# A change to a kernel

A Trainium2 kernel in Tile for eight cores. Each change is traced through the code before it is run; then its result is given, and at the end why.

## The inputs

From the reference program:

~~~python
D_MODEL = 1024
BATCH = 1
SEQ = 1024
DEPTH = 2
N_CONV_LAYERS = DEPTH // 2
N_ATTN_LAYERS = DEPTH - N_CONV_LAYERS
N_HEADS = 8
HEAD_DIM = D_MODEL // (2 * N_HEADS)
V_HEAD_DIM = 2 * HEAD_DIM
CONV_WIDTH = 31
FFN_CONV_WIDTH = 3
D_FF = ((8 * D_MODEL // 3 + 255) // 256) * 256
N_BUCKETS = 32
MAX_DISTANCE = 128
MAX_EXACT = N_BUCKETS // 2
Q_BLOCK = 128
EPS = 1e-6
kernel_name = "yoco_conformer_diffattn_hybrid"
_drawn_inputs = setup_float32
def setup_float32(seed: int = 0) -> dict:
    key = jax.random.key(0)
    ks = jax.random.split(key, 25)
    f32 = jnp.float32
    def nrm(k, shape, s):
        return jax.random.normal(k, shape, f32) * s
    D, F, H, A, Bn = D_MODEL, D_FF, N_HEADS, N_CONV_LAYERS, N_ATTN_LAYERS
    return {
        "x": nrm(ks[0], (BATCH, SEQ, D), 1.0),
        "c": nrm(ks[1], (BATCH, D), 1.0),
        "mod_w": nrm(ks[2], (DEPTH, D, 6 * D), D ** -0.5),
        "mod_b": nrm(ks[3], (DEPTH, 6 * D), 0.02),
        "norm_g": 1.0 + nrm(ks[4], (DEPTH, 4, D), 0.05),
        "cm_w1": nrm(ks[5], (A, D, 2 * D), D ** -0.5),
        "cm_b1": nrm(ks[6], (A, 2 * D), 0.02),
        "cm_dw": nrm(ks[7], (A, CONV_WIDTH, D), CONV_WIDTH ** -0.5),
        "cm_dwb": nrm(ks[8], (A, D), 0.02),
        "cm_ln_g": 1.0 + nrm(ks[9], (A, D), 0.05),
        "cm_ln_b": nrm(ks[10], (A, D), 0.02),
        "cm_w2": nrm(ks[11], (A, D, D), D ** -0.5),
        "cm_b2": nrm(ks[12], (A, D), 0.02),
        "kv_norm_g": 1.0 + nrm(ks[13], (D,), 0.05),
        "w_k": nrm(ks[14], (D, H * 2 * HEAD_DIM), D ** -0.5),
        "w_v": nrm(ks[15], (D, H * V_HEAD_DIM), D ** -0.5),
        "w_q": nrm(ks[16], (Bn, D, H * 2 * HEAD_DIM), D ** -0.5),
        "lam": nrm(ks[17], (Bn, 4, HEAD_DIM), 0.1),
        "subln_g": 1.0 + nrm(ks[18], (Bn, V_HEAD_DIM), 0.05),
        "w_o": nrm(ks[19], (Bn, H * V_HEAD_DIM, D), (H * V_HEAD_DIM) ** -0.5),
        "rel_bias": nrm(ks[20], (N_BUCKETS, H), 0.5),
        "ffn_w_in": nrm(ks[21], (DEPTH, D, 2 * F), D ** -0.5),
        "ffn_dw": nrm(ks[22], (DEPTH, FFN_CONV_WIDTH, 2 * F), FFN_CONV_WIDTH ** -0.5),
        "ffn_dwb": nrm(ks[23], (DEPTH, 2 * F), 0.02),
        "ffn_w_out": nrm(ks[24], (DEPTH, F, D), F ** -0.5),
    }
def setup_float32(seed=0):
    import zlib
    import numpy as np
    out = dict(_drawn_inputs(seed))
    spreads = {}
    factors = {'cm_b1': 4.677, 'cm_ln_b': 3.483, 'lam': 3.822, 'ffn_dwb': 3.51}
    for name, (base, spread) in spreads.items():
        noise = np.random.default_rng([zlib.crc32(name.encode()), seed]).standard_normal(out[name].shape)
        drawn = base * np.exp(spread * noise) if base else spread * noise
        out[name] = __import__('jax').numpy.asarray(drawn.astype(out[name].dtype))
    for name, factor in factors.items():
        out[name] = (out[name] * factor).astype(out[name].dtype)
    return out
def setup_inputs():
    return {k: jnp.asarray(v).astype(jnp.bfloat16) for k, v in setup_float32(0).items()}
~~~

## The kernel

This version passes the check below. Parts that the changes do not touch are left out, as marked.

~~~python
import math
import numpy as np
import concourse.bass as bass
from concourse import mybir
from concourse.libnrt import PhysicalAddress
from concourse.replica_groups import get_dma_mask_from_physical, logical_to_physical_core_id
BF = mybir.dt.bfloat16
I32 = mybir.dt.int32
F32 = mybir.dt.float32
ACTF = mybir.ActivationFunctionType
ALU = mybir.AluOpType
AX = mybir.AxisListType
D = 1024
S = 1024
KT = 8
P = 128
F = 2816
NJ = 22
EPS = 1e-6
GROUPS = [list(range(8))]
ALL = ("core_a", "core_b", "hbm")
def input_shard_spec():
    return {
        "x": (None, ALL, None),
        "c": (None, ALL),
        "mod_w": (None, ALL, None),
        "cm_dw": (None, None, ALL),
        "cm_dwb": (None, ALL),
        "w_k": (None, ALL),
        "w_v": (None, ALL),
        "w_q": (None, None, ALL),
        "rel_bias": (None, ALL),
    }
def _bucket(n):
    if n < 16:
        return n
    large = 16 + int(
        np.float32(np.log(np.float32(n) / np.float32(16)))
        / np.float32(math.log(128 / 16))
        * np.float32(16)
    )
    return min(large, 31)
def _bias_onehot():
    oh = np.zeros((32, 384), np.float32)
    mask = np.zeros((1, 384), np.float32)
    for m in range(384):
        n = 255 - m
        if n < 0:
            mask[0, m] = -1e30
        else:
            oh[_bucket(n), m] += 1.0
            oh[31, m] -= 1.0
    return oh, mask
def kernel(tc, ins, outs):
# ... lines 55 to 62 left out
    tscr = nc.dram_tensor("bias_scratch", [1, 384], BF)
    lam_init = 0.8 - 0.6 * math.exp(-0.3)
    pid = nc.partition_id()
    V = nc.vector
    A = nc.scalar
    G = nc.gpsimd
    PE = nc.tensor
    def act(out, in_, func, **kw):
        return A.activation(out, in_, func, **kw)
    with tc.sbuf_pool(name="const", bufs=1) as cp, tc.sbuf_pool(name="wts", bufs=1) as wp, tc.sbuf_pool(
        name="work", bufs=1
    ) as sp:
        conv_guard = tc.sbuf_pool(name="convp", bufs=1)
        cvp = conv_guard.__enter__()
        x_rows = sp.tile([P, D], BF, name="x_rows")
        nc.sync.dma_start(out=x_rows[:], in_=ins["x"][0, :, :])
        ident = cp.tile([P, P], BF, name="ident")
        A.dma_start(out=ident[:], in_=ident_d[:, :])
        c_col = cp.tile([P, 1], BF, name="c_col")
        A.dma_start(out=c_col[:], in_=ins["c"][0:1, :].rearrange("o p -> p o"))
        mw_et = wp.tile([P, 2048], BF, name="mw_e", tag="ffnw", bufs=12)
        mw_e = mw_et[:]
        nc.sync.dma_start(out=mw_e, in_=ins["mod_w"][0, :, 0:2048])
        vA = cp.tile([P, P], BF, name="vA")
        vB = cp.tile([P, P], BF, name="vB")
        vM = cp.tile([96, P], BF, name="vM")
        dwx = cp.tile([32, 4, 32], BF, name="dwx")
        V.memset(dwx[:, 0, :], 0.0)
        def rows(ap, n):
            return ap.rearrange("(r p) -> r p", p=P)
# ... lines 93 to 96 left out
        G.dma_start(out=vA[66:67, :], in_=ins["cm_dwb"][0:1, :])
# ... lines 98 to 101 left out
        w1x = wp.tile([P, 2, KT, 256], BF, name="w1x", tag="ffnw", bufs=12)
        w1, w1s = w1x[:, 0], w1x[:, 1]
        for h in range(2):
            nc.sync.dma_start(
                out=w1[:, :, h * P : (h + 1) * P],
                in_=ins["cm_w1"][0, :, bass.ds(pid * P + h * D, P)].rearrange("(k p) c -> p k c", p=P),
            )
        nc.sync.dma_start(
            out=vA[64:66, :], in_=ins["cm_b1"][0, :].rearrange("(h c) -> h c", h=2)[:, bass.ds(pid * P, P)]
        )
        ones = cp.tile([P, P], BF, name="ones")
        V.memset(ones[:], 1.0)
        onesf = cp.tile([1, P], F32, name="onesf")
        V.memset(onesf[:], 1.0)
        nhalf = cp.tile([P, 8], F32, name="nhalf")
        V.memset(nhalf[:], -0.5)
        identf = cp.tile([P, P], F32, name="identf")
        V.tensor_copy(identf[:], ident[:])
        def behind(ins, first):
            tc.add_manual_dep(
                ins.ins,
                first.ins.name,
                mybir.DependencyInfo(mybir.DependencyClass.NoSync, mybir.DependencyReason.DATA),
                reason="bank opener",
            )
        scr = cp.tile([8, 8], BF, name="gate_scr")
        def gate(src):
            gate.n += 1
            return nc.sync.dma_start(out=scr[gate.n : gate.n + 1, 0:2], in_=src)
        gate.n = -1
        def load(g, out, in_):
            d = nc.sync.dma_start(out=out, in_=in_)
            behind(d, g)
            return d
        win = [[None] * 11, [None] * 11]
        wout = [[None] * 6, [None] * 6]
        def ffn_load(gate, l, lo, hi, part=(0, 1)):
            last = gate
            for c in range(lo, hi):
                if c < 11:
                    t = win[l][c]
                    if t is None:
                        t = wp.tile([P, KT, 512], BF, name=f"win{l}_{c}", tag="ffnw", bufs=12)
# ... lines 145 to 151 left out
                else:
                    c -= 11
                    n = 4 if c < 5 else 2
                    t = wp.tile([P, 4, D], BF, name=f"wout{l}_{c}", tag="ffnw", bufs=12)
                    for kk in range(0, n, 2):
# ... lines 157 to 161 left out
                        )
                    wout[l][c] = t
            return last
        def bcast_collective(out, inp, pat, kind):
            with tc.collective(replica_groups=GROUPS, shared_outs=[out], sems=1) as cc:
                (recv,) = cc.sems
                inc = cc.remote_dma_broadcast_einops(out, inp, remote_sem=recv, **{kind: pat})
                cc.wait_inc(recv, inc, acquire=[out])
        grep = cp.tile([P, D], F32, name="grep")
        def gather(parts):
            with tc.collective(replica_groups=GROUPS, shared_outs=[p[0] for p in parts], sems=len(parts)) as cc:
                incs = [
                    cc.remote_dma_broadcast_einops(o, i, remote_sem=r, **{(k or ["repeat"])[0]: pat})
                    for (o, i, pat, *k), r in zip(parts, cc.sems)
                ]
                for p, n, r in zip(parts, incs, cc.sems):
                    cc.wait_inc(r, n, acquire=[p[0]])
        def rstd_col(ss, n, name):
            w = ss.shape[1]
            r = sp.tile([P, w], F32, name=f"r_{name}", tag="rc", bufs=4)
            V.tensor_scalar(r[:], ss, 1.0 / n, EPS, ALU.mult, ALU.add)
            return powhalf(r, w, name)
        def powhalf(r, w, name):
            y = sp.tile([P, w], F32, name=f"y_{name}", tag="ryc", bufs=4)
            powhalf.last = G.tensor_tensor(y[:], r[:], nhalf[:, 0:w], ALU.pow)
            return y
        def spread(dst, col):
            return PE.matmul(dst, col.broadcast_to([P, P]), identf[:], start=True, stop=True)
        def bc(ap2, n):
            return ap2.unsqueeze(1).broadcast_to([P, n, P])
        uT = cvp.tile([P, 31 + S], BF, name="uT")
        V.memset(uT[:, 0:31], 0.0)
        x4 = cvp.tile([P, 4, 1052], BF, name="x4")
        t4 = cvp.tile([P, 32, 32], BF, name="t4")
        with tc.psum_pool(name="psA", bufs=1) as pp:
            ssq = sp.tile([P, 1], F32, name="ssq")
            junk = sp.tile([P, D], BF, name="junk", tag="big", bufs=2)
            V.scalar_tensor_tensor(junk[:], x_rows[:], 1.0, x_rows[:], ALU.mult, ALU.mult, accum_out=ssq[:])
            xms0 = sp.tile([P, 1], F32, name="xms0")
            V.tensor_scalar(xms0[:], ssq[:], 1.0 / D, EPS, ALU.mult, ALU.add)
            rs0 = powhalf(xms0, 1, "x0")
            xn = sp.tile([P, D], BF, name="xn_rows", tag="big", bufs=2)
            xnT = sp.tile([P, KT, P], BF, name="xnT0", tag="xnT", bufs=2)
            for h in range(2):
                V.tensor_scalar(xn[:, h * 512 : (h + 1) * 512], x_rows[:, h * 512 : (h + 1) * 512], rs0[:, 0:1], None, ALU.mult)
                pt = pp.tile([P, 4, P], F32, name="pt", tag="a", bufs=4)
# ... lines 208 to 211 left out
            cact = cp.tile([P, 1], BF, name="cact")
            act(cact[:], c_col[:], ACTF.Silu)
            pm = pp.tile([P, 512], F32, name="pm_e", tag="b", bufs=2)
            for t in range(16):
                PE.matmul(pm[:, t : t + 1], mw_e[:, t * P : (t + 1) * P], cact[:], start=True, stop=True)
            mpe = cp.tile([P, 16], F32, name="mpe")
            V.tensor_copy(mpe[:], pm[:, 0:16])
            mge = cp.tile([P, 8, 16], F32, name="mge")
            xg = [sp.tile([P, 8, 2, P], BF, name=f"xg0_{h}", tag=f"xg{h}", bufs=1) for h in range(4)]
            gather(
                [(mge[:], mpe[:], "R p f -> S p R f")]
                + [(xg[h][:], xnT[:, 2 * h : 2 * h + 2, :], "R p k f -> S p R k f") for h in range(4)]
            )
            pv = pp.tile([P, 512], F32, name="pv", tag="b", bufs=2)
# ... lines 226 to 228 left out
            cA = cp.tile([P, 195], F32, name="cA")
            behind(V.tensor_copy(cA[:], pv[:, 0:195]), lastc)
            ng = lambda l, i: cA[:, (l * 4 + i) * 8 : (l * 4 + i) * 8 + 8]
            dwbc = cA[:, 66:67]
            mb = cA[:, 67:163]
            dcl = cA[:, 163:195]
            M = cp.tile([P, 96], F32, name="M")
            V.tensor_reduce(M[:, 0:16], mge[:].rearrange("p r t -> p t r"), AX.X, ALU.add)
            V.tensor_tensor(M[:, 0:16], M[:, 0:16], mb[:, 0:16], ALU.add)
            mv = lambda l, s: M[:, l * 48 + s * 8 : l * 48 + s * 8 + 8]
            Am0 = cp.tile([P, 8], F32, name="Am0")
            V.scalar_tensor_tensor(Am0[:], mv(0, 1), 1.0, ng(0, 0), ALU.add, ALU.mult)
            shb0 = cp.tile([P, 8], BF, name="shb0")
# ... lines 242 to 247 left out
            pb = pp.tile([P, 512], F32, name="pb", tag="b", bufs=2)
# ... lines 249 to 251 left out
            bab = cp.tile([P, 2], F32, name="bab")
            V.tensor_tensor(bab[:], pb[:, 0:2], cA[:, 64:66], ALU.add)
            hbg = cp.tile([P, 1], F32, name="hbg")
            hb = V.tensor_scalar(hbg[:], bab[:, 1:2], 0.5, None, ALU.mult)
            msk = cp.tile([P, 32], F32, name="msk")
# ... lines 257 to 265 left out
            wm = pp.tile([P, 512], F32, name="warm0", tag="a", bufs=4)
# ... lines 267 to 269 left out
            for h in range(4):
                for s in range(2):
                    for m in (1, 0):
                        if h == 0:
                            pu[s, m] = pp.tile([P, 512], F32, name=f"pu{s}{m}", tag="a", bufs=4)
                        for k in range(2):
                            kk = h * 2 + k
                            PE.matmul(
                                pu[s, m][:],
                                w1s[:, kk, m * P : (m + 1) * P],
                                xg[h][:, s * 4 : s * 4 + 4, k, :],
                                start=(kk == 0),
                                stop=(kk == 7),
                            )
            g1 = gate(xg[0][0:1, 0, 0, 0:2])
            lnb_rows = [("cm_ln_g", 0), ("cm_ln_b", 8)]
            mwr = wp.tile([P, 4096], BF, name="mwr", tag="ffnw", bufs=12)
# ... lines 287 to 292 left out
            anti = cp.tile([P, P], BF, name="anti")
            load(g1, anti[:], anti_d[:, :])
            oh = cp.tile([32, 384], BF, name="oh")
            load(g1, oh[:], oh_d[:, :])
            mrow = cp.tile([1, 384], F32, name="mrow")
            load(g1, mrow[:], mask_d[:, :])
            relc = cp.tile([32, 1], BF, name="relc")
            load(g1, relc[:], ins["rel_bias"][:, :])
            lamr = cp.tile([1, 256], BF, name="lamr")
            load(g1, lamr[:], ins["lam"][0:1, :, :].rearrange("o a b -> o (a b)"))
            b2row = cp.tile([1, D], BF, name="b2row")
            load(g1, b2row[:], ins["cm_b2"][0:1, :])
            vF = cp.tile([88, 4, P], BF, name="vF")
            load(g1, vF[:, 0:3, :], ins["ffn_dw"][:, :, :].rearrange("l t (j p) -> (l t j) p", p=P).rearrange("(i r) p -> r i p", r=88))
            load(g1, vF[:, 3, :], ins["ffn_dwb"][:, :].rearrange("l (j p) -> (l j) p", p=P))
            w2 = wp.tile([P, KT, D], BF, name="w2", tag="wo")
            def w2_load(g, k):
                load(g, w2[:, k : k + 2, :], ins["cm_w2"][0, k * P : (k + 2) * P, :].rearrange("(k p) c -> p k c", p=P))
# ... lines 311 to 313 left out
            cu = cvp.tile([P, S], BF, name="cu")
            for s in range(2):
                th = cvp.tile([P, 512], BF, name="th", tag="th", bufs=2)
                act(th[:], pu[s, 1][:], ACTF.Tanh, bias=hbg[:], scale=0.5)
                av = cvp.tile([P, 512], BF, name="av", tag="av", bufs=2)
                V.tensor_scalar(av[:], pu[s, 0][:], bab[:, 0:1], None, ALU.add)
                V.scalar_tensor_tensor(uT[:, 31 + s * 512 : 31 + (s + 1) * 512], th[:], 1.0, av[:], ALU.add, ALU.mult)
                lo, hi = (0, 540) if s == 0 else (540, 1052)
                for g in range(4):
                    for i in range(4):
                        dst = x4[i * 32 : (i + 1) * 32, g, lo:hi]
                        src = uT[g * 32 : (g + 1) * 32, lo + i : hi + i]
                        e = (g * 4 + i) % 16
                        if e in (3, 7, 11, 15):
                            act(dst, src, ACTF.Copy)
                        elif e in (1, 9):
                            G.tensor_copy(dst, src)
                        else:
                            V.tensor_copy(dst, src)
            pm2 = pp.tile([P, 512], F32, name="pm_r", tag="b", bufs=2)
            for t in range(32):
                PE.matmul(pm2[:, t : t + 1], mwr[:, t * P : (t + 1) * P], cact[:], start=True, stop=True)
            mpr = cp.tile([P, 32], F32, name="mpr")
            V.tensor_copy(mpr[:], pm2[:, 0:32])
            mgr = cp.tile([P, 8, 32], F32, name="mgr")
            for s in range(2):
                pcs = pp.tile([P, 512], F32, name=f"pc{s}", tag="b", bufs=2)
# ... lines 341 to 351 left out
            cg = sp.tile([P, KT, P], BF, name="cg", tag="xg0", bufs=1)
# ... lines 353 to 358 left out
            pf = pp.tile([P, 512], F32, name="pf", tag="b", bufs=2)
# ... lines 360 to 362 left out
            cF = cp.tile([P, 377], F32, name="cF")
            V.tensor_copy(cF[:], pf[:, 0:377])
            pbias = pp.tile([1, 384], F32, name="pbias", tag="b", bufs=2)
            PE.matmul(pbias[:], relc[:], oh[:], start=True, stop=True)
            trow = cp.tile([1, 384], BF, name="trow")
            V.tensor_tensor(trow[:], pbias[:], mrow[:], ALU.add)
            brev = cp.tile([P, 256], BF, name="brev")
            lp = cp.tile([1, 2, 64], F32, name="lp")
            lv = lamr[:].rearrange("o (a b c) -> o a b c", a=2, b=2)
            V.tensor_tensor(lp[:], lv[:, :, 0, :], lv[:, :, 1, :], ALU.mult)
            ls = cp.tile([1, 2], F32, name="ls")
            V.tensor_reduce(ls[:], lp[:], AX.X, ALU.add)
            lng, lnb, kvg, subg = (cF[:, 352:360], cF[:, 360:368], cF[:, 368:376], cF[:, 376:377])
            sqc = sp.tile([P, KT, P], BF, name="sqc", tag="big", bufs=2)
# ... lines 377 to 380 left out
            pst = pp.tile([P, 2], F32, name="pst", tag="b", bufs=2)
# ... lines 382 to 385 left out
            mo = cvp.tile([P, 2], F32, name="mo")
            V.tensor_scalar(mo[:, 0:1], pst[:, 0:1], 1.0 / D, None, ALU.mult)
            V.tensor_scalar(mo[:, 1:2], pst[:, 1:2], 1.0 / D, EPS, ALU.mult, ALU.add)
            var = cvp.tile([P, 1], F32, name="var")
            V.scalar_tensor_tensor(var[:], mo[:, 0:1], mo[:, 0:1], mo[:, 1:2], ALU.mult, ALU.subtract)
            V.tensor_scalar(var[:], var[:], -1.0, EPS, ALU.mult, ALU.max)
            lrs = powhalf(var, 1, "ln")
            ln_pow = powhalf.last
            mu = pp.tile([P, P], F32, name="mu", tag="a", bufs=4)[:]
            musp = spread(mu, mo[:, 0:1])
            wm = pp.tile([P, 512], F32, name="warm1", tag="a", bufs=4)
            for _ in range(8):
                behind(PE.matmul(wm[:, 0:P], ident[:], ones[:], start=True, stop=True), musp)
            lrb = pp.tile([P, P], F32, name="lrb", tag="a", bufs=4)[:]
# ... lines 400 to 402 left out
            ctr = sp.tile([P, KT, P], F32, name="ctr", tag="f32t", bufs=1)
            ctn = cvp.tile([P, KT, P], F32, name="ctn")
            act_u = sp.tile([P, KT, P], BF, name="act_u", tag="xg1", bufs=1)
            for h in range(2):
                ks = slice(h * 4, h * 4 + 4)
                V.tensor_tensor(ctr[:, ks, :], cg[:, ks, :], bc(mu, 4), ALU.subtract)
            for h in range(2):
                ks = slice(h * 4, h * 4 + 4)
                lctn = V.tensor_tensor(ctn[:, ks, :], ctr[:, ks, :], bc(lrb, 4), ALU.mult)
                for k in range(h * 4, h * 4 + 4):
                    act(act_u[:, k, :], ctn[:, k, :], ACTF.Silu, bias=lnb[:, k : k + 1], scale=lng[:, k : k + 1])
            Gm, Af, Gf = {}, {}, {}
            def gains(l, lo, src, first):
                w = src.shape[2]
                m = V.tensor_reduce(M[:, lo : lo + w], src.rearrange("p r t -> p t r"), AX.X, ALU.add)
                behind(m, first)
                V.tensor_tensor(M[:, lo : lo + w], M[:, lo : lo + w], mb[:, lo : lo + w], ALU.add)
                for dst, s, i in ((Gm, 2, 1), (Gf, 5, 3)):
                    dst[l] = cp.tile([P, 8], F32, name=f"G{s}_{l}")
                    V.tensor_tensor(dst[l][:], mv(l, s), ng(l, i), ALU.mult)
                Af[l] = cp.tile([P, 8], F32, name=f"Af_{l}")
                V.scalar_tensor_tensor(Af[l][:], mv(l, 4), 1.0, ng(l, 2), ALU.add, ALU.mult)
            gains(0, 16, mgr[:], lctn)
        conv_guard.__exit__(None, None, None)
        hg = [cp.tile([P, 9, 16], BF, name=f"hg{l}") for l in range(2)]
        for l in range(2):
            V.memset(hg[l][:, 0, :], 0.0)
        CH = ((0, 512), (512, 768), (768, 1024))
        def rowproj(pp, src, wt, nk, x, bias_row=None, outer=0, after_pe=None, hook=None):
            y = [pp.tile([P, 512], F32, name=f"yr{c}", tag="gv", bufs=4) for c in range(3)]
            yg = sp.tile([P, D], F32, name="yg", tag="f32t", bufs=1)
            jk = [sp.tile([P, D], BF, name=f"jk{i}", tag="big", bufs=2) for i in range(2)]
            st = sp.tile([P, 3, 3], F32, name="st", tag="rst", bufs=2)
            tot = sp.tile([P, 3], F32, name="tot", tag="rtot", bufs=2)
            def mm(k, c):
                lo, hi = CH[c]
                return PE.matmul(y[c][:, 0 : hi - lo], src(k), wt(k, lo, hi), start=(k == 0 and bias_row is None), stop=(k == nk - 1))
            if bias_row is not None:
                for c, (lo, hi) in enumerate(CH):
                    PE.matmul(y[c][:, 0 : hi - lo], ones[0:1, :], bias_row[:, lo:hi], start=True, stop=False)
            for k in range(outer):
                for c in range(3):
                    mm(k, c)
            la = lv = None
            def on_a(m):
                nonlocal la
                if la is not None:
                    behind(m, la)
                la = m
            def sg(c):
                lo, hi = CH[c]
                on_a(act(jk[0][:, lo:hi], yg[:, lo:hi], ACTF.Square, accum_out=st[:, c, 1:2]))
            for c, (lo, hi) in enumerate(CH):
                for k in range(outer, nk):
                    lp_ = mm(k, c)
                yc = y[c][:, 0 : hi - lo]
                on_a(act(jk[0][:, lo:hi], yc, ACTF.Square, accum_out=st[:, c, 0:1]))
                m = V.tensor_tensor(yg[:, lo:hi], yc, grep[:, lo:hi], ALU.mult)
                if lv is not None:
                    behind(m, lv)
                lv = V.scalar_tensor_tensor(
                    jk[1][:, lo:hi], yg[:, lo:hi], 2.0, x[:, lo:hi], ALU.mult, ALU.mult, accum_out=st[:, c, 2:3]
                )
                behind(lv, m)
                if c == 0:
                    sg(0)
                if c == 1:
                    G.tensor_tensor(tot[:, 0:1], st[:, 0, 0:1], st[:, 1, 0:1], ALU.add)
                    G.tensor_scalar(tot[:, 0:1], tot[:, 0:1], EPS * D, None, ALU.add)
            sg(1)
            sg(2)
            proj.last_act = la
            return yg, st, tot, lp_, la, lv
        def proj():
            pass
        def warm(pp, n, first, shape=[P, P], tag="gv"):
            w = pp.tile(shape, F32, name="warm", tag=tag, bufs=4)
            for _ in range(n):
                m = PE.matmul(w[:, 0:P], ident[:], ones[:], start=True, stop=True)
                behind(m, first)
            return m
        def gain_rows(pp, Gc, first, tag="st"):
            out = []
            for h in range(2):
                pg = pp.tile([P, 512], F32, name="pg", tag=tag, bufs=4)
                for j in range(4):
                    m = spread(pg[:, j * P : (j + 1) * P], Gc[:, h * 4 + j : h * 4 + j + 1])
                    if first is not None:
                        behind(m, first)
                out.append(pg)
            return out, m
        def stats(pr, xms, name):
            yg, st, tot, _, la, lv = pr
            r = sp.tile([P, 1], F32, name=f"r_{name}", tag="rc", bufs=4)
            m = G.tensor_scalar(r[:], st[:, 2, 0:1], tot[:, 0:1], 1.0 / D, ALU.add, ALU.mult)
            rs = powhalf(r, 1, name)
            if xms is None:
                return rs, None, lv
            bt = sp.tile([P, 2], F32, name=f"bt_{name}", tag="cf", bufs=2)
            behind(G.tensor_tensor(tot[:, 1:3], st[:, 0, 1:3], st[:, 1, 1:3], ALU.add), powhalf.last)
            G.tensor_tensor(bt[:], st[:, 2, 1:3], tot[:, 1:3], ALU.add)
            v = sp.tile([P, 1], F32, name=f"v_{name}", tag="vv1", bufs=2)
            G.tensor_scalar(v[:], bt[:, 0:1], rs[:], bt[:, 1:2], ALU.mult, ALU.add)
            G.tensor_scalar(v[:], v[:], rs[:], 1.0 / D, ALU.mult, ALU.mult)
            G.tensor_scalar(v[:], v[:], xms[:, 0:1], EPS, ALU.add, ALU.max)
            return rs, powhalf(v, 1, f"{name}2"), lv
        def residual(pp, pr, x, xms, name, filler):
            yg, st, tot, lp_, la, _ = pr
            rs, r2, lv = stats(pr, xms, name)
            lf = filler(lp_)
            xn = sp.tile([P, D], F32, name=f"x_{name}", tag="xr", bufs=2)
            xb = sp.tile([P, D], BF, name=f"xb_{name}", tag="big", bufs=2)
            pt = []
            for h in range(2):
                cs = slice(h * 512, h * 512 + 512)
                m = V.scalar_tensor_tensor(xn[:, cs], yg[:, cs], rs[:, 0:1], x[:, cs], ALU.mult, ALU.add)
                behind(m, lv)
                lv = m
            for h in range(2):
                cs = slice(h * 512, h * 512 + 512)
                if h == 0:
                    m = act(xb[:, cs], xn[:, cs], ACTF.Copy, scale=r2[:, 0:1])
                    behind(m, la)
                else:
                    m = V.tensor_scalar(xb[:, cs], xn[:, cs], r2[:, 0:1], None, ALU.mult)
                    behind(m, lv)
                    lv = m
                p = pp.tile([P, 4, P], F32, name="ptx", tag="st", bufs=4)
                for j in range(4):
                    lt = PE.matmul(p[:, j, :], xb[:, (h * 4 + j) * P : (h * 4 + j + 1) * P], ident[:], start=True, stop=True)
                    behind(lt, lf)
                pt.append(p)
            return xn, pt, lv, lt
        def mean_sq(x, name, first):
            jk = sp.tile([P, D], BF, name="jk2", tag="big", bufs=2)
            xm = sp.tile([P, 1], F32, name=f"xm_{name}", tag="xms", bufs=2)
            behind(act(jk[:], x[:], ACTF.Square, accum_out=xm[:]), first)
            m = G.tensor_scalar(xm[:], xm[:], 1.0 / D, EPS, ALU.mult, ALU.add)
            return xm
        def ffn(pp, l, pr, x, xms, parts):
            with tc.sbuf_pool(name=f"ffnp{l}", bufs=1, reuse_waits="tile") as fp:
                return ffn_body(pp, fp, l, pr, x, xms, parts)
        def ffn_body(pp, fp, l, pr, x, xms, parts):
            sh = mv(l, 3)
            ht = fp.tile([P, KT, 130], BF, name=f"ht{l}", tag="ht", bufs=1)
            hx = fp.tile([P, KT, 2], F32, name=f"hx{l}", tag="hx", bufs=1)
            hl = fp.tile([P, KT, 2], BF, name=f"hl{l}", tag="hl", bufs=1)
            pgs = []
            def filler(first):
                g, m = gain_rows(pp, Gf[l], warm(pp, 4, first))
                pgs.extend(g)
                return warm(pp, 12, m)
            x, pt, lv, lt = residual(pp, pr, x, xms, f"h{l}", filler)
            def sv(m):
                nonlocal lv
                behind(m, lv)
                lv = m
                return m
            col = lambda ap, n: ap.unsqueeze(2).broadcast_to([P, n, 2])
            for h in range(2):
                ks = slice(h * 4, h * 4 + 4)
                sv(V.tensor_tensor(hx[:, ks, :], pt[h][:, :, 126:128], col(Af[l][:, ks], 4), ALU.mult))
            sv(V.tensor_tensor(hl[:], hx[:], col(sh, 8), ALU.add))
            bcast_collective(hg[l][:, 1:9, :], hl[:].rearrange("p k t -> p (k t)"), "R p f -> S p R f", "repeat")
            for k in range(KT):
                src = pt[k // 4][:, k % 4, :]
                if k > 3:
                    sv(V.tensor_scalar(ht[:, k, 2:130], src, Af[l][:, k : k + 1], sh[:, k : k + 1], ALU.mult, ALU.add))
                else:
                    lht = act(ht[:, k, 2:130], src, ACTF.Identity, bias=sh[:, k : k + 1], scale=Af[l][:, k : k + 1])
            sv(V.tensor_copy(ht[:, :, 0:2], hg[l][:, bass.ds(pid, 1), :].rearrange("p o (k t) -> p (o k) t", t=2)))
            for h in range(2):
                la = act(grep[:, h * 512 : h * 512 + 512], pgs[h][:], ACTF.Copy)
# ... lines 576 to 579 left out
            u2 = fp.tile([P, NJ, P], BF, name=f"u2_{l}", tag="u2", bufs=1)
            dcol = lambda tap, j: cF[:, l * 132 + tap * 44 + j : l * 132 + tap * 44 + j + 1]
            bcol = lambda j: cF[:, 264 + l * 44 + j : 264 + l * 44 + j + 1]
            for j in range(NJ):
                c, o = j // 2, (j % 2) * P
                pu = pp.tile([P, 2, 130], F32, name="pgv", tag="gv", bufs=4)
# ... lines 586 to 590 left out
                tt = fp.tile([P, 2, P], F32, name="tt", tag="tt", bufs=3)
                for h in range(2):
                    jj = h * NJ + j
                    act(tt[:, h, :], pu[:, h, 2:130], ACTF.Identity, bias=bcol(jj), scale=dcol(2, jj))
                    V.scalar_tensor_tensor(tt[:, h, :], pu[:, h, 1:129], dcol(1, jj), tt[:, h, :], ALU.mult, ALU.add)
                    V.scalar_tensor_tensor(tt[:, h, :], pu[:, h, 0:128], dcol(0, jj), tt[:, h, :], ALU.mult, ALU.add)
                sg = fp.tile([P, P], F32, name="sg", tag="sg", bufs=3)
                act(sg[:], tt[:, 0, :], ACTF.Silu)
                G.tensor_tensor(u2[:, j, :], sg[:], tt[:, 1, :], ALU.mult)
            y = rowproj(pp, lambda k: u2[:, k, :], lambda k, lo, hi: wout[l][k // 4][:, k % 4, lo:hi], NJ, x, outer=16)
            if l == 1:
                return final(pp, fp, y, x)
            mw1 = [wp.tile([P, 4096 - 2048 * i], BF, name=f"mw1_{i}", tag="ffnw", bufs=12) for i in range(2)]
            for h in range(3):
                g3 = load(g3, mw1[h // 2][:, (h % 2) * 2048 : (h % 2 + 1) * 2048], ins["mod_w"][1, :, h * 2048 : (h + 1) * 2048])
            load(g3, tscr[:, :], trow[:])
            load(g3, brev[:], bass.AP(tscr, 0, [[1, P], [1, 256]]))
            mp1 = cp.tile([P, 48], F32, name="mp1")
            le = cp.tile([1, 2], F32, name="le")
            def hook(first):
                pm1 = pp.tile([P, 512], F32, name="pm_1", tag="st", bufs=4)
                first = warm(pp, 8, first)
                for t in range(48):
                    m = PE.matmul(pm1[:, t : t + 1], mw1[t // 32][:, (t % 32) * P : (t % 32 + 1) * P], cact[:], start=True, stop=True)
                    behind(m, first)
                c = act(mp1[:], pm1[:, 0:48], ACTF.Copy)
                behind(c, y[4])
                behind(act(le[:], ls[:], ACTF.Exp), c)
                return warm(pp, 26, m)
            xb = sp.tile([P, KT, P], BF, name="xb_a", tag="xnT", bufs=2)
            x, pt, lv, lt = residual(pp, y, x, xms, "fr0", hook)
            for i in range(4):
                ks = slice(2 * i, 2 * i + 2)
                src = pt[i // 2][:, (i % 2) * 2 : (i % 2) * 2 + 2, :]
                if i < 2:
                    proj.last_act = act(xb[:, ks, :], src, ACTF.Copy)
                else:
                    m = V.tensor_copy(xb[:, ks, :], src)
                    behind(m, lv)
                    lv = m
            warm(pp, 24, lt)
            return x, xb, lv, g3, mp1, le
        def final(pp, fp, pr, x):
            yg = pr[0]
            rs, _, lv = stats(pr, None, "fin")
            xo = fp.tile([P, 4, 256], BF, name="xo")
            fin = [sp.tile([P, 8, 256], BF, name=f"fin{h}", tag=f"xg{h}", bufs=1) for h in range(4)]
            for h in range(4):
                V.memset(fin[h][:], 0.0)
            for h in range(4):
                cs = slice(h * 256, h * 256 + 256)
                m = V.scalar_tensor_tensor(xo[:, h, :], yg[:, cs], rs[:, 0:1], x[:, cs], ALU.mult, ALU.add)
                behind(m, lv)
                lv = m
            with tc.collective(replica_groups=GROUPS, shared_outs=[f[:] for f in fin], sems=4) as cc:
                for arm in tc.SwitchCoreId([mybir.EngineType.Pool]):
                    rank = arm.logical % 8
                    node = arm.node_id_4
                    phys = lambda r: logical_to_physical_core_id(arm.logical - rank + r, node)
                    to = PhysicalAddress.from_phys(phys(0), node_id=node)
                    for h in range(4):
                        cc.remote_dma(
                            fin[h][:, rank, :],
                            xo[:, h, :],
                            remote_sem=cc.sems[h],
                            pid=to.pnc,
                            routing_id=to.rid,
                            dma_engine_mask=get_dma_mask_from_physical(phys(rank), to.phys),
                        )
                    if rank == 0:
                        inc = sum(bin(get_dma_mask_from_physical(phys(r), to.phys)).count("1") for r in range(8))
                        for h in range(4):
                            cc.wait_inc(cc.sems[h], inc, acquire=[fin[h][:]])
            for h in range(4):
                nc.sync.dma_start(
                    out=outs[0][0, :, h * 256 : (h + 1) * 256].rearrange("(r p) f -> p r f", p=P), in_=fin[h][:]
                )
        with tc.psum_pool(name="psB", bufs=1) as pp:
            pgs, _ = gain_rows(pp, Gm[0], None)
            for h in range(2):
                V.tensor_copy(grep[:, h * 512 : h * 512 + 512], pgs[h][:])
            y = rowproj(pp, lambda k: act_u[:, k, :], lambda k, lo, hi: w2[:, k, lo:hi], KT, x_rows, bias_row=b2row)
            x2, xb, xbl, g3, mp1, le = ffn(pp, 0, y, x_rows, xms0, 6)
            mg1 = cp.tile([P, 8, 48], F32, name="mg1")
            xg = [sp.tile([P, 8, 2, P], BF, name=f"xg1_{h}", tag=f"xg{h}", bufs=1) for h in range(4)]
            gather(
                [(mg1[:], mp1[:], "R p f -> S p R f")]
                + [(xg[h][:], xb[:, 2 * h : 2 * h + 2, :], "R p k f -> S p R k f") for h in range(4)]
            )
        wq = wp.tile([P, KT, P], BF, name="wq")
        wk = wp.tile([P, KT, P], BF, name="wk")
        wv = wp.tile([P, KT, P], BF, name="wv")
        for t, src in ((wk, ins["w_k"][:, :]), (wq, ins["w_q"][0, :, :]), (wv, ins["w_v"][:, :])):
            load(g3, t[:], src.rearrange("(k p) c -> p k c", p=P))
        at_guard = tc.sbuf_pool(name="attp", bufs=1, reuse_waits="tile")
        ap_ = at_guard.__enter__()
        g4 = gate(xb[0:1, 7, 0:2])
        wo = wp.tile([P, KT, D], BF, name="wo", tag="wo")
# ... lines 689 to 691 left out
        oT = ap_.tile([P, S], BF, name="oT")
        so = cp.tile([P, 1], F32, name="so")
        dsil = cp.tile([P, 1], F32, name="dsil")
        epsc = cp.tile([P, 1], F32, name="epsc")
        V.memset(epsc[:], EPS)
        oq = ap_.tile([P, 8, P], BF, name="oq")
        oss = ap_.tile([P, 8], F32, name="oss")
        with tc.psum_pool(name="psC", bufs=1) as pp:
            lastof = {}
            def seq(e, m):
                if e in lastof:
                    behind(m, lastof[e])
                lastof[e] = m
                return m
            nlam = cp.tile([1, 1], F32, name="nlam")
            wqs = wp.tile([P, KT, P], BF, name="wqs")
            behind(V.tensor_tensor(nlam[:], le[:, 1:2], le[:, 0:1], ALU.subtract), xbl)
            def fold(t, d, col):
                for k in range(KT):
                    if k % 2:
                        fold.a = act(d[:, k, :], t[:, k, :], ACTF.Copy, scale=col[:, k : k + 1])
                        behind(fold.a, proj.last_act)
                    else:
                        m = V.tensor_scalar(d[:, k, :], t[:, k, :], col[:, k : k + 1], None, ALU.mult)
                        behind(m, xbl)
                return m
            fold(wk, wk, kvg)
            gains(1, 48, mg1[:], fold(wv, wv, kvg))
            Am1 = cp.tile([P, 8], F32, name="Am1")
            V.scalar_tensor_tensor(Am1[:], mv(1, 1), 1.0, ng(1, 0), ALU.add, ALU.mult)
            V.tensor_scalar(Am1[:], Am1[:], 0.125, None, ALU.mult)
            shb1 = cp.tile([P, 8], BF, name="shb1")
# ... lines 724 to 729 left out
            bq = cp.tile([P, 1], F32, name="bq")
            nlamc = cp.tile([P, 1], F32, name="nlamc")
            kT = ap_.tile([P, S], BF, name="kT")
            qT = ap_.tile([P, S], BF, name="qT")
            vv = ap_.tile([P, KT, P], BF, name="vv")
            pkq, pv_, op_ = {}, {}, {}
            def qk(h, i, wt):
                if h == 0:
                    pkq[i] = pp.tile([P, S], F32, name=f"pkq{i}", tag="s", bufs=2)
                for s in range(2):
                    for k in range(h * 2, h * 2 + 2):
                        seq("pe", PE.matmul(
                            pkq[i][:, s * 512 : (s + 1) * 512], wt[:, k, :], xg[h][:, s * 4 : s * 4 + 4, k % 2, :], start=(k == 0), stop=(k == 7)
                        ))
            def vproj(h):
                for s in range(2):
                    if h == 0:
                        pv_[s] = pp.tile([P, 4, P], F32, name="pvv", tag="pa", bufs=2)
                    for r in range(4):
                        for k in range(h * 2, h * 2 + 2):
                            seq("pe", PE.matmul(
                                pv_[s][:, r, :],
                                xg[h][:, s * 4 + r, k % 2, :],
                                wv[:, k, :],
                                start=(k == 0 and r == 0),
# ... lines 755 to 763 left out
            pbl = pp.tile([P, 512], F32, name="pbl", tag="po", bufs=1)
# ... lines 765 to 777 left out
            ORDER = (7, 1, 5, 3, 6, 2, 4, 0)
            class Q:
                pass
            st = {}
            def score(qb, c):
                n = (qb + 1) * P
                b = st.setdefault(qb, Q())
                if c == 0:
                    b.s, b.mx, b.l, b.p = [], [], [], []
                s_ = pp.tile([P, S], F32, name=f"s{c}", tag="s", bufs=2)
                r0 = c * 64
                for ch in range(0, n, 512):
                    w = min(512, n - ch)
                    lo = max(ch, (qb - 1) * P, 0)
                    hi = ch + w
                    near = lo < hi
                    seq("pe", PE.matmul(
                        s_[:, ch : ch + w],
                        qT[r0 : r0 + 64, qb * P : (qb + 1) * P],
                        kT[r0 : r0 + 64, ch : ch + w],
                        start=True,
                        stop=not near,
                    ))
                    if near:
                        off = lo - (qb - 1) * P
                        seq("pe", PE.matmul(s_[:, lo:hi], anti[:], brev[:, off : off + hi - lo], start=False, stop=True))
                b.s.append(s_)
            def rowmax(qb, c):
                b, n = st[qb], (qb + 1) * P
                mx = ap_.tile([P, 1], F32, name="mx", tag="mx", bufs=4)
                seq("v", V.tensor_reduce(mx[:], b.s[c][:, 0:n], AX.X, ALU.max, negate=True))
                b.mx.append(mx)
            def expo(qb, c):
                b, n = st[qb], (qb + 1) * P
                l = ap_.tile([P, 1], F32, name="l", tag="l", bufs=6)
                pr = ap_.tile([P, S], BF, name=f"pr{c}", tag="pr", bufs=5)
                seq("a", act(pr[:, 0:n], b.s[c][:, 0:n], ACTF.Exp, bias=b.mx[c][:], accum_out=l[:]))
                b.l.append(l)
                b.p.append(pr)
            def diag(qb):
                b = st[qb]
                b.dg = ap_.tile([P, 2, P], BF, name="dg", tag="dg", bufs=3)
                for c in range(2):
                    rl = ap_.tile([P, 1], F32, name="rl", tag="rl", bufs=4)
                    seq("v", V.reciprocal(rl[:], b.l[c][:]))
                    if c == 0:
                        m = V.tensor_scalar(b.dg[:, c, :], ident[:], rl[:, 0:1], None, ALU.mult)
                    else:
                        m = V.tensor_scalar(b.dg[:, c, :], ident[:], rl[:, 0:1], nlamc[:, 0:1], ALU.mult, ALU.mult)
                    seq("v", m)
            def mix(qb):
                b = st[qb]
                b.aT = ap_.tile([P, KT, P], BF, name="aT", tag="aT", bufs=2)
                b.pa = []
                for g in range(0, qb + 1, 4):
                    m = min(4, qb + 1 - g)
                    pa = pp.tile([P, 4, P], F32, name="pa", tag="pa", bufs=2)
# ... lines 835 to 840 left out
            def evac(qb, part):
                b = st[qb]
                for g, m, pa in b.pa:
                    if part == "a" and g == 0:
                        seq("a", act(b.aT[:, g : g + m, :], pa[:, 0:m, :], ACTF.Copy))
                    if part == "v" and g:
                        seq("v", V.tensor_copy(b.aT[:, g : g + m, :], pa[:, 0:m, :]))
            def value(qb):
                b = st[qb]
                b.po = pp.tile([P, 512], F32, name="po", tag="po", bufs=1)
                for kb in range(qb + 1):
                    seq("pe", PE.matmul(b.po[:, 0:P], b.aT[:, kb, :], vv[:, kb, :], start=(kb == 0), stop=(kb == qb)))
                seq("v", V.tensor_copy(oq[:, ORDER.index(qb), :], b.po[:, 0:P]))
            def sumsq(qb):
                i = ORDER.index(qb)
                jk = ap_.tile([P, P], BF, name="jk", tag="jk", bufs=1)
                seq("a", act(jk[:], st[qb].po[:, 0:P], ACTF.Square, accum_out=oss[:, i : i + 1]))
            orow = {}
            def head_rms(lo, hi):
                r = sp.tile([P, hi - lo], F32, name=f"r_o{lo}", tag="rc", bufs=4)
                seq("v", V.tensor_scalar(r[:], oss[:, lo:hi], 1.0 / P, EPS, ALU.mult, ALU.add))
                orow[lo] = powhalf(r, hi - lo, f"o{lo}")
            def head_out(lo, hi):
                od = ap_.tile([P, 4, P], BF, name="od", tag="od", bufs=1)
                pot = pp.tile([P, 4, P], F32, name="pot", tag="pa", bufs=2)
                par = ORDER[lo] % 2
                v = oT[:].rearrange("p (a b f) -> p a b f", b=2, f=P)[:, :, par, :]
                for i in range(lo, hi):
                    seq("v", V.tensor_scalar(od[:, i - lo, :], ident[:], orow[lo][:, i - lo : i - lo + 1], None, ALU.mult))
                for i in range(lo, hi):
                    seq("pe", PE.matmul(pot[:, ORDER[i] // 2, :], oq[:, i, :], od[:, i - lo, :], start=True, stop=True))
                a = sorted(ORDER[i] // 2 for i in range(lo, hi))
                sl = slice(a[0], a[-1] + 1)
                return seq("a", act(v[:, sl, :], pot[:, sl, :], ACTF.Copy, scale=so[:, 0:1]))
            score(7, 0)
# ... lines 876 to 884 left out
            for h in range(2):
                pg = pp.tile([P, 512], F32, name="pg", tag=("w", "po")[h], bufs=1)
# ... lines 887 to 889 left out
            wt_ = pp.tile([P, 512], F32, name="wrm", tag="w", bufs=1)
            def busy(n):
                for _ in range(n):
                    seq("pe", PE.matmul(wt_[:], ident[:], kT[:, 0:512], start=True, stop=True))
            for i in range(8):
# ... lines 895 to 897 left out
                p2 = ORDER[i - 2] if i > 1 else None
                if nx is not None:
                    score(nx, 0)
                    rowmax(nx, 0)
                    expo(nx, 0)
                diag(qb)
                if p1 is not None:
                    mix(p1)
                    evac(p1, "a")
                else:
                    for h in range(2):
                        seq("a", act(grep[:, h * 512 : h * 512 + 512], pgs[h][:], ACTF.Copy))
                if nx is not None:
                    score(nx, 1)
                    rowmax(nx, 1)
                    expo(nx, 1)
                if p1 is not None:
                    evac(p1, "v")
                if p2 is not None:
                    value(p2)
                    sumsq(p2)
# ... lines 919 to 935 left out
        og = sp.tile([P, KT, P], BF, name="og", tag="xg0", bufs=1)
        bcast_collective(og[:], oT[:].rearrange("p (s f) -> p s f", s=8), "R p S f -> S p R f", "rearrange")
        with tc.psum_pool(name="psD", bufs=1) as pp:
            warm(pp, 24, lastpe)
            y = rowproj(pp, lambda k: og[:, k, :], lambda k, lo, hi: wo[:, k, lo:hi], KT, x2)
            ffn_load(gate(oT[0:1, 0:2]), 1, 10, 12)
            at_guard.__exit__(None, None, None)
            ffn(pp, 1, y, x2, xm2, 12)
~~~

## The check

Each version is built for the chip and then run in the instruction-level simulator with its race detector on. The run must end, and the outputs must be finite and agree with the reference within bounds. A version can fail by a data race, a semaphore race, a deadlock, NaN or inf, wrong values, a read of memory that it has not written, or a refusal by the build. The simulator fills memory that was never written with NaN and refuses most reads of bytes that still belong to an earlier tile. Tile gives a tile its slot at its first write; tiles of one tag take their slots in the order in which the code first writes them, while other ready work may be reordered; a deadlock over slots is found when the kernel is built. The race detector takes semaphore waits and drains, with what follows from them, as order. Queue order serves between TensorE's matmuls and transposes, except in the row-tile case below; on another engine it does not order a compute instruction's write after an earlier compute instruction's read, whatever the distance. It also counts as data races, when nothing orders them, two engines on one PSUM bank and 32-partition quadrant, reads included; two matmuls from different row tiles of one tiling mode into one bank and quadrant; and two Pool instructions in which different Q7 cores both read or both write the same 16 partitions, the cores being counted from each operand's start partition. A wait on an engine's compute instruction covers its earlier compute instructions. Most reads of SBUF or PSUM bytes last written under another tensor's name are refused, padding included.

## Change 1, to the kernel above

~~~diff
--- before.py
+++ after.py
@@ -428,7 +428,7 @@
         for l in range(2):
             V.memset(hg[l][:, 0, :], 0.0)
         CH = ((0, 512), (512, 768), (768, 1024))
-        def rowproj(pp, src, wt, nk, x, bias_row=None, outer=0, after_pe=None, hook=None):
+        def rowproj(pp, src, wt, nk, x, bias_row=None, outer=0, rms_only=False):
             y = [pp.tile([P, 512], F32, name=f"yr{c}", tag="gv", bufs=4) for c in range(3)]
             yg = sp.tile([P, D], F32, name="yg", tag="f32t", bufs=1)
             jk = [sp.tile([P, D], BF, name=f"jk{i}", tag="big", bufs=2) for i in range(2)]
@@ -452,6 +452,9 @@
             def sg(c):
                 lo, hi = CH[c]
                 on_a(act(jk[0][:, lo:hi], yg[:, lo:hi], ACTF.Square, accum_out=st[:, c, 1:2]))
+            def early_sum():
+                G.tensor_tensor(tot[:, 0:1], st[:, 0, 0:1], st[:, 1, 0:1], ALU.add)
+                G.tensor_scalar(tot[:, 0:1], tot[:, 0:1], EPS * D, None, ALU.add)
             for c, (lo, hi) in enumerate(CH):
                 for k in range(outer, nk):
                     lp_ = mm(k, c)
@@ -460,17 +463,21 @@
                 m = V.tensor_tensor(yg[:, lo:hi], yc, grep[:, lo:hi], ALU.mult)
                 if lv is not None:
                     behind(m, lv)
+                lv = m
+                if rms_only:
+                    if c == 1:
+                        early_sum()
+                    continue
                 lv = V.scalar_tensor_tensor(
                     jk[1][:, lo:hi], yg[:, lo:hi], 2.0, x[:, lo:hi], ALU.mult, ALU.mult, accum_out=st[:, c, 2:3]
                 )
                 behind(lv, m)
-                if c == 0:
+                if c == 1:
+                    early_sum()
                     sg(0)
-                if c == 1:
-                    G.tensor_tensor(tot[:, 0:1], st[:, 0, 0:1], st[:, 1, 0:1], ALU.add)
-                    G.tensor_scalar(tot[:, 0:1], tot[:, 0:1], EPS * D, None, ALU.add)
-            sg(1)
-            sg(2)
+            if not rms_only:
+                sg(1)
+                sg(2)
             proj.last_act = la
             return yg, st, tot, lp_, la, lv
         def proj():
@@ -597,7 +604,7 @@
                 sg = fp.tile([P, P], F32, name="sg", tag="sg", bufs=3)
                 act(sg[:], tt[:, 0, :], ACTF.Silu)
                 G.tensor_tensor(u2[:, j, :], sg[:], tt[:, 1, :], ALU.mult)
-            y = rowproj(pp, lambda k: u2[:, k, :], lambda k, lo, hi: wout[l][k // 4][:, k % 4, lo:hi], NJ, x, outer=16)
+            y = rowproj(pp, lambda k: u2[:, k, :], lambda k, lo, hi: wout[l][k // 4][:, k % 4, lo:hi], NJ, x, outer=16, rms_only=l == 1)
             if l == 1:
                 return final(pp, fp, y, x)
             mw1 = [wp.tile([P, 4096 - 2048 * i], BF, name=f"mw1_{i}", tag="ffnw", bufs=12) for i in range(2)]
@@ -633,22 +640,20 @@
         def final(pp, fp, pr, x):
             yg = pr[0]
             rs, _, lv = stats(pr, None, "fin")
-            xo = fp.tile([P, 4, 256], BF, name="xo")
-            fin = [sp.tile([P, 8, 256], BF, name=f"fin{h}", tag=f"xg{h}", bufs=1) for h in range(4)]
-            for h in range(4):
-                V.memset(fin[h][:], 0.0)
-            for h in range(4):
-                cs = slice(h * 256, h * 256 + 256)
+            xo = fp.tile([P, 2, 512], BF, name="xo")
+            fin = [wp.tile([P, 8, 512], BF, name=f"fin{h}", tag="ffnw", bufs=12) for h in range(2)]
+            for h in range(2):
+                cs = slice(h * 512, h * 512 + 512)
                 m = V.scalar_tensor_tensor(xo[:, h, :], yg[:, cs], rs[:, 0:1], x[:, cs], ALU.mult, ALU.add)
                 behind(m, lv)
                 lv = m
-            with tc.collective(replica_groups=GROUPS, shared_outs=[f[:] for f in fin], sems=4) as cc:
+            with tc.collective(replica_groups=GROUPS, shared_outs=[f[:] for f in fin], sems=2) as cc:
                 for arm in tc.SwitchCoreId([mybir.EngineType.Pool]):
                     rank = arm.logical % 8
                     node = arm.node_id_4
                     phys = lambda r: logical_to_physical_core_id(arm.logical - rank + r, node)
                     to = PhysicalAddress.from_phys(phys(0), node_id=node)
-                    for h in range(4):
+                    for h in range(2):
                         cc.remote_dma(
                             fin[h][:, rank, :],
                             xo[:, h, :],
@@ -659,11 +664,11 @@
                         )
                     if rank == 0:
                         inc = sum(bin(get_dma_mask_from_physical(phys(r), to.phys)).count("1") for r in range(8))
-                        for h in range(4):
+                        for h in range(2):
                             cc.wait_inc(cc.sems[h], inc, acquire=[fin[h][:]])
-            for h in range(4):
+            for h in range(2):
                 nc.sync.dma_start(
-                    out=outs[0][0, :, h * 256 : (h + 1) * 256].rearrange("(r p) f -> p r f", p=P), in_=fin[h][:]
+                    out=outs[0][0, :, h * 512 : (h + 1) * 512].rearrange("(r p) f -> p r f", p=P), in_=fin[h][:]
                 )
         with tc.psum_pool(name="psB", bufs=1) as pp:
             pgs, _ = gain_rows(pp, Gm[0], None)
~~~

### Trace

1. The hunks, in order.
 - `rowproj` signature: `after_pe` and `hook` go, `rms_only=False` comes in.
 - New helper `early_sum()`: two Pool instructions on `tot[:, 0:1]`, reading `st[:, 0, 0:1]` and `st[:, 1, 0:1]`.
 - Column-chunk loop: `lv = m`. With `rms_only`, the second Vector product and all `sg` calls are skipped. Otherwise `sg(0)` moves from trip c=0 to trip c=1, behind `early_sum()`.
 - The `ffn_body` call passes `rms_only=l == 1`.
 - `final`: `xo` goes from [P,4,256] to [P,2,512]. `fin` goes from four [P,8,256] tiles of `sp` (tags xg0 to xg3) to two [P,8,512] tiles of `wp` (tag `ffnw`, 12 slots). The four `V.memset(fin[h][:], 0.0)` go. Semaphores go from 4 to 2, and the send, wait and store loops from 4 trips to 2.

2. Signature. The printed calls pass `bias_row=b2row`, `outer=16, rms_only=l == 1`, or neither. None names `after_pe` or `hook`, and the printed body of `rowproj` never reads them. Nothing breaks here.

3. Loop with `rms_only` False (layer 0 FFN and both projections).
 - Trip c=0: Square of `y[0]` into `st[:,0,0:1]`; `m` writes `yg[:, 0:512]`; `lv = m`; then `lv` becomes the scalar_tensor_tensor writing `st[:,0,2:3]`, with `behind(lv, m)`.
 - Trip c=1: Square of `y[1]`; the product into `yg[:, 512:768]`, put behind the previous `lv`; its accumulation; then `early_sum()` and `sg(0)`.
 - Trip c=2: Square of `y[2]`, the product and its accumulation. After the loop come `sg(1)` and `sg(2)`.

 Could the moved `sg(0)` close a cycle with the `on_a` chain? The Scalar order is now y0, y1, sg0, y2, sg1, sg2, and each edge points to an earlier traced instruction. `sg(0)` reads `yg[:, 0:512]`, written in trip 0. No cycle.

4. Does `early_sum()` read anything unwritten? At c=1, `st[:,0,0:1]` and `st[:,1,0:1]` have both been produced by the Squares of trips 0 and 1. The following `sg(0)` writes `st[:,0,1:2]`, which is another column. `tot[:,0:1]` = sum + EPS·D, as before. Tile orders Pool behind Scalar through these tile accesses.

5. Loop with `rms_only` True (layer 1 FFN).
 - Trip 0 writes `st[:,0,0:1]` and `yg[:,0:512]`, then continues.
 - Trip 1 does the same for 512:768 and runs `early_sum()`.
 - Trip 2 writes `st[:,2,0:1]` and `yg[:,768:1024]`.

 What then reads the skipped columns? `final` calls `stats(pr, None, "fin")`. That reads `st[:, 2, 0:1]` and `tot[:, 0:1]`, and returns at `if xms is None: return rs, None, lv` before it touches columns 1 and 2 or `tot[:,1:3]`. The returned `lv` is the last product, so it is not None. `jk[1]` is never written, so it takes no slot and has no reader. The values match the old ones: r = (st2 + tot)/D.

6. `xo` and the arithmetic of `final`. Trip h=0 covers columns 0:512 of `yg` and `x`; trip h=1 covers 512:1024. `xo` is 2·512·2 = 2048 bytes per partition, the same as 4·256·2. The scalar_tensor_tensor operands `yg`, `x` (F32 `xn`) and `rs[:, 0:1]` are all in SBUF, and only the width changes. This is legal.

7. Slots for `fin`. Each tile is 8·512·2 = 8192 bytes. A `win` tile is 8·512·2 = 8192 and a `wout` tile is 4·1024·2 = 8192, so `fin` fits the slot size without growth.

 Does taking slots 40 and 41 of the tag wait in a circle? Earlier `ffnw` tiles: `mw_e`, `w1x`, `mwr`, 11+6 for layer 0, two `mw1_` tiles, 11+6 for layer 1, in all 1+1+1+17+2+17 = 39. `fin` comes after all of them and needs two `win1` tiles released. Their last readers are the layer 1 gate/value matmuls, which precede `rowproj` and do not depend on `fin`. Part of `ffn_load` and of `ffn_body` is left out, but the printed order of layer 1 (`win`, then `wout`, then `final`) leaves no later owner to wait for. No circle shows.

8. Semaphores. `sems=2`; senders use `cc.sems[h]`, h=0,1; rank 0 waits on each for `inc`, the total of DMA mask bits over the eight ranks. Each rank sends once per h, so `inc` per semaphore is as before. The store loop writes 512-wide slices, h=0: 0:512 and h=1: 512:1024, covering the output. Counts and shapes agree.

9. Who writes `fin` before it is read? The readers are

 `nc.sync.dma_start(out=outs[0][0, :, h * 512 : (h + 1) * 512]..., in_=fin[h][:])`

 This loop stands after the `with tc.collective` block and outside `for arm in tc.SwitchCoreId(...)`, so all eight cores run it.

 The only remaining writer is `cc.remote_dma(fin[h][:, rank, :], xo[:, h, :], ..., pid=to.pnc, routing_id=to.rid)`, with `to = PhysicalAddress.from_phys(phys(0), ...)`. Its target is always logical rank 0.
 - Rank 0: all eight rows R=0..7 of each `fin[h]` arrive, and the wait on `inc` covers them. Its store reads landed data.
 - Rank 1: it sends row 1 to rank 0. No one sends to rank 1. Its own `fin[0]` receives zero bytes.
 - Rank 4 and rank 7: the same; both 8 KiB tiles stay untouched.

10. Does anything else fill those bytes on ranks 1 to 7? Before the change `V.memset(fin[h][:], 0.0)` wrote every byte on every core under the name `fin{h}`. The diff deletes it and puts nothing in its place. Naming the tiles in `shared_outs` and `acquire` moves no data, and the `wait_inc` runs only under `if rank == 0`. By step 7 the tag has had 39 earlier tiles over 12 slots, so the slots of `fin` hold earlier weight tiles. On ranks 1 to 7 the store would therefore read bytes last written under a weight tile's name.

11. Would an earlier failure pre-empt this? On rank 0 the remote writes could land in a weight slot still in use, if a sender runs ahead. Tile describes ready signals in a collective, for which peers wait, and the gathers into `mge` and `xg` use the same mechanism without a memset. The printed lines leave no unordered access here. The change to `rowproj` closed in steps 3 to 5.

12. Weighing. The `rms_only` path, the slot size, the semaphore counts and the slices all hold. The one fault is the store of `fin[h]` on the seven cores that receive nothing, now that the memset is gone and the tiles live in recycled `ffnw` slots. It occurs on every schedule, because no instruction orders or supplies a write there. The forecast is a refused read of bytes that still belong to an earlier tile.

Verdict before the run: it reads memory that it has not written, or goes out of bounds (chance of passing: 8 in 100).

### Result

The version read memory that it had not written, or went out of bounds.

~~~text
concourse.bass_interp.WorkerFailure: Worker process crashed during simulation: 2 (exit code 1), 4 (exit code 1), 6 (exit code 1), 7 (exit code 1)
Worker 2 raised RuntimeError: Attempt to read data for sbuf tensor fin0_3249 (id: 385) accessed memory that's potentially conflicting with
- win1_5_1734 (line 144, id: 188)
(The other workers' errors are in this exception's `raised`, and on stderr.)
~~~

## Trying a fix

Steps 9 and 10 found this fault. The message's fin0_3249 is `fin[0]`, and win1_5_1734 (line 144) is the earlier `ffnw` tile whose bytes remain. The named workers 2, 4, 6 and 7 receive nothing, so a local write of both `fin` tiles must return before the collective.

~~~diff
--- before.py
+++ after.py
@@ -643,4 +643,6 @@
             xo = fp.tile([P, 2, 512], BF, name="xo")
             fin = [wp.tile([P, 8, 512], BF, name=f"fin{h}", tag="ffnw", bufs=12) for h in range(2)]
+            for h in range(2):
+                V.memset(fin[h][:], 0.0)
             for h in range(2):
                 cs = slice(h * 512, h * 512 + 512)
~~~

Each core now writes all 8192 bytes per partition of both `fin` tiles, so the seven cores without arrivals store zeros, as before the change. The two wide sends and the `ffnw` slots stay. The memsets wait for the old weight tiles' last readers, which come earlier and do not need `fin`. The risk is a hidden race between a peer's write and the memset, but the collective stands behind the memset as it did in the passing kernel. Chance of passing: 90 in 100.

The patched version passed the check.

The run confirms that zeroing `fin` on every core removes the refused read, and no second fault showed; it was not run on a chip. The patch cures the fault, keeping the wide tiles, two sends and the `rms_only` path. It gives up one part of the change, the removal of the memsets, now two instead of four. The statement before the diff that a local write "must return" is too strong: it suffices that no core reads a `fin` tile that nothing wrote there.

## Why change 1 failed

The rule that decides the case is the check's: most reads of SBUF or PSUM bytes last written under another tensor's name are refused, and the store's read of `fin[0]` was one of them. The announced wait supplies nothing on the other cores: as called here, `cc.wait_inc` only declares the count that later uses of the `acquire` buffers wait for, and it moves no data.

In the passing kernel `V.memset(fin[h][:], 0.0)` wrote each `fin` tile on all cores before the collective, so the stores outside the rank-0 arm read zeros where no rows arrived.

On a chip (not run) ranks 1 to 7 of the failing version would store old weight bytes into their own output copies; whether anyone reads those copies is not printed.

The trace in hindsight. Steps 9 and 10 decided it and hold: all sends target rank 0, and the deleted memset was the only local writer of `fin` on the others.

Step 10's words that the `wait_inc` "runs only under `if rank == 0`" are inexact. The call executes nothing there: it declares a count in that arm, and the store after the join waits for the largest count over the arms, to which the join pads the other arms. The finding does not depend on this, because no wait writes the buffer.

Step 7's count of 39 is right, yet its no-circle finding leaned on the left-out parts of `ffn_load` and `ffn_body`; the run did get as far as reading `fin`. Step 11 rested on unprinted ready signals. The patched version still receives in a recycled weight slot and passed, but there the local memset comes first, so its pass does not test the landing without one.

To carry over. When a memset of a collective's receive buffer is removed, check on every core, receivers and non-receivers alike, who writes the buffer before each later read, above all if the buffer moves into a recycled tag.
